# PSUM pool split, the accumulators of the expert loop and the spill-count table in the MoE part of a two-layer hybrid DiT kernel

A Trainium2 kernel in Tile, reviewed for correctness before it was run.

## The reference

~~~python
import jax, jax.numpy as jnp
from jax import lax
import numpy as np
D_MODEL = 1024
BATCH = 1
SEQ = 512
DEPTH = 2
GRID_W = 64
CTX_LEN = 256
A_GROUPS = 4
A_GROUP_DIM = 128
A_WIDTH = A_GROUPS * A_GROUP_DIM
B_WIDTH = 512
CONV_WIDTH = 31
CONV_PAD = (CONV_WIDTH - 1) // 2
AB_IN = A_WIDTH + 2 * B_WIDTH
AB_MIX = A_WIDTH + B_WIDTH
C_HEADS = 4
C_KV_HEADS = 2
C_GROUP = C_HEADS // C_KV_HEADS
C_HEAD_DIM = 128
C_WIDTH = C_HEADS * C_HEAD_DIM
C_KV_WIDTH = C_KV_HEADS * C_HEAD_DIM
D_HEADS = 4
D_NOPE = 128
D_ROPE = 64
D_V = 128
Q_LORA = 384
KV_LORA = 256
D_WIDTH = D_HEADS * D_V
CD_IN = C_WIDTH + 2 * C_KV_WIDTH + Q_LORA + KV_LORA + D_ROPE
CD_SPLITS = [C_WIDTH, C_WIDTH + C_KV_WIDTH, C_WIDTH + 2 * C_KV_WIDTH,
             C_WIDTH + 2 * C_KV_WIDTH + Q_LORA, C_WIDTH + 2 * C_KV_WIDTH + Q_LORA + KV_LORA]
CD_MIX = C_WIDTH + D_WIDTH
Q_BLOCK = 128
ROPE_THETA = 10000.0
N_GROUPS = 4
EXPERTS_PER_GROUP = 8
N_EXPERTS = N_GROUPS * EXPERTS_PER_GROUP
TOP_K = 2
EXPERT_FF = 512
EXPERT_BLOCK = 128
N_MOD = 6
RMS_EPS = 1e-6
MOD_INIT = 0.5
ROUTER_BIAS_INIT = 0.01
N_EVEN = (DEPTH + 1) // 2
N_ODD = DEPTH // 2
kernel_name = 'hybrid_fourier_conv_gqa_mla_hmoe_dit'
def rmsnorm(x, g):
    xf = x.astype(jnp.float32)
    y = xf * lax.rsqrt(jnp.mean(xf * xf, axis=-1, keepdims=True) + RMS_EPS)
    return y.astype(x.dtype) * g
def axial_rope_tables(row, col, dim):
    n_freq = dim // 4
    inv = ROPE_THETA ** (-jnp.arange(n_freq, dtype=jnp.float32) / n_freq)
    ang = jnp.concatenate([row[:, None] * inv[None, :], col[:, None] * inv[None, :]], axis=-1)
    return jnp.cos(ang), jnp.sin(ang)
def apply_rope(x, cos, sin):
    xf = x.astype(jnp.float32).reshape(x.shape[:-1] + (x.shape[-1] // 2, 2))
    xr, xi = xf[..., 0], xf[..., 1]
    c = cos[None, :, None, :]
    s = sin[None, :, None, :]
    out = jnp.stack([xr * c - xi * s, xr * s + xi * c], axis=-1)
    return out.reshape(x.shape).astype(x.dtype)
def block_attention(q, k, v, scale):
    b, s, kh, g, d = q.shape
    nb = s // Q_BLOCK
    qb = jnp.moveaxis(q.reshape(b, nb, Q_BLOCK, kh, g, d), 1, 0)
    def one_block(qblk):
        sc = jnp.einsum('bqhgd,bkhd->bhgqk', qblk, k).astype(jnp.float32) * scale
        p = jax.nn.softmax(sc, axis=-1).astype(v.dtype)
        return jnp.einsum('bhgqk,bkhe->bqhge', p, v)
    o = lax.map(one_block, qb)
    return jnp.moveaxis(o, 0, 1).reshape(b, s, kh, g, v.shape[-1])
def fourier_conv_mixer(h, w_in, conv_w, conv_b, conv_g, w_out):
    b, L, _ = h.shape
    p = h @ w_in
    pa, pu, pg = jnp.split(p, [A_WIDTH, A_WIDTH + B_WIDTH], axis=-1)
    fa = pa.astype(jnp.float32).reshape(b, L, A_GROUPS, A_GROUP_DIM)
    ya = jnp.fft.fft2(fa, axes=(1, 3), norm='ortho').real.reshape(b, L, A_WIDTH).astype(h.dtype)
    u = pu * jax.nn.sigmoid(pg)
    u = lax.conv_general_dilated(u, conv_w[:, None, :], (1,), [(CONV_PAD, CONV_PAD)],
                                 dimension_numbers=('NWC', 'WIO', 'NWC'),
                                 feature_group_count=B_WIDTH) + conv_b
    yb = jax.nn.silu(rmsnorm(u, conv_g))
    return jnp.concatenate([ya, yb], axis=-1) @ w_out
def cd_project(t, w_in, q_g, k_g, cq_g, ckv_g, w_uq, w_ukv):
    bt, L, _ = t.shape
    q, k, v, cq, ckv, kr = jnp.split(t @ w_in, CD_SPLITS, axis=-1)
    q = rmsnorm(q.reshape(bt, L, C_HEADS, C_HEAD_DIM), q_g)
    k = rmsnorm(k.reshape(bt, L, C_KV_HEADS, C_HEAD_DIM), k_g)
    v = v.reshape(bt, L, C_KV_HEADS, C_HEAD_DIM)
    qd = (rmsnorm(cq, cq_g) @ w_uq).reshape(bt, L, D_HEADS, D_NOPE + D_ROPE)
    kvd = (rmsnorm(ckv, ckv_g) @ w_ukv).reshape(bt, L, D_HEADS, D_NOPE + D_V)
    kd_rope = kr[:, :, None, :]
    return (q, k, v, qd[..., :D_NOPE], qd[..., D_NOPE:], kvd[..., :D_NOPE], kd_rope, kvd[..., D_NOPE:])
def cd_attend(q, qdn, qdr, k, v, kdn, kdr, vd):
    b, L = q.shape[:2]
    oc = block_attention(q.reshape(b, L, C_KV_HEADS, C_GROUP, C_HEAD_DIM), k, v, C_HEAD_DIM ** -0.5)
    qd = jnp.concatenate([qdn, qdr], axis=-1)[:, :, :, None, :]
    kd = jnp.concatenate([kdn, jnp.broadcast_to(kdr, kdn.shape[:-1] + (D_ROPE,))], axis=-1)
    od = block_attention(qd, kd, vd, (D_NOPE + D_ROPE) ** -0.5)
    return jnp.concatenate([oc.reshape(b, L, C_WIDTH), od.reshape(b, L, D_WIDTH)], axis=-1)
def attn_mla_mixer(h, hc, w_in, q_g, k_g, cq_g, ckv_g, w_uq, w_ukv, w_out, rope_c, rope_d, with_ctx_out):
    q, k, v, qdn, qdr, kdn, kdr, vd = cd_project(h, w_in, q_g, k_g, cq_g, ckv_g, w_uq, w_ukv)
    cq, ck, cv, cqdn, cqdr, ckdn, ckdr, cvd = cd_project(hc, w_in, q_g, k_g, cq_g, ckv_g, w_uq, w_ukv)
    q, k = apply_rope(q, *rope_c), apply_rope(k, *rope_c)
    qdr, kdr = apply_rope(qdr, *rope_d), apply_rope(kdr, *rope_d)
    cat = lambda a, b: jnp.concatenate([a, b], axis=1)
    y = cd_attend(q, qdn, qdr, cat(ck, k), cat(cv, v), cat(ckdn, kdn), cat(ckdr, kdr), cat(cvd, vd)) @ w_out
    yc = cd_attend(cq, cqdn, cqdr, ck, cv, ckdn, ckdr, cvd) @ w_out if with_ctx_out else None
    return y, yc
def routed_experts(h, e_idx, e_w, w_gate, w_up, w_down):
    n_tok, d = h.shape
    n_exp = w_gate.shape[0]
    n_asg = e_idx.shape[0] * e_idx.shape[1]
    n_blocks = (n_asg + n_exp * (EXPERT_BLOCK - 1) + EXPERT_BLOCK - 1) // EXPERT_BLOCK
    n_rows = n_blocks * EXPERT_BLOCK
    flat_e = e_idx.reshape(-1)
    flat_tok = jnp.arange(n_asg, dtype=jnp.int32) // e_idx.shape[1]
    flat_w = e_w.reshape(-1)
    order = jnp.argsort(flat_e)
    sorted_e = flat_e[order]
    counts = jnp.bincount(flat_e, length=n_exp)
    padded = (counts + EXPERT_BLOCK - 1) // EXPERT_BLOCK * EXPERT_BLOCK
    padded_end = jnp.cumsum(padded)
    start = jnp.cumsum(counts) - counts
    dest = (padded_end - padded)[sorted_e] + jnp.arange(n_asg, dtype=jnp.int32) - start[sorted_e]
    row_tok = jnp.full((n_rows,), n_tok, jnp.int32).at[dest].set(flat_tok[order])
    row_w = jnp.zeros((n_rows,), h.dtype).at[dest].set(flat_w[order])
    block_exp = jnp.minimum(jnp.searchsorted(padded_end, jnp.arange(n_blocks, dtype=jnp.int32) * EXPERT_BLOCK,
                                             side='right'), n_exp - 1)
    h_pad = jnp.concatenate([h, jnp.zeros((1, d), h.dtype)], axis=0)
    xb = h_pad[row_tok].reshape(n_blocks, EXPERT_BLOCK, d)
    def expert_block(args):
        xblk, e = args
        return (jax.nn.silu(xblk @ w_gate[e]) * (xblk @ w_up[e])) @ w_down[e]
    yb = lax.map(expert_block, (xb, block_exp)).reshape(n_rows, d)
    return jnp.zeros((n_tok + 1, d), h.dtype).at[row_tok].add(yb * row_w[:, None])[:n_tok]
def hier_moe(h, grp_w, grp_b, exp_w, exp_b, w_gate, w_up, w_down):
    n = h.shape[0]
    g_logit = (h @ grp_w).astype(jnp.float32) + grp_b.astype(jnp.float32)
    g_idx = jnp.argmax(g_logit, axis=-1).astype(jnp.int32)
    g_prob = jnp.take_along_axis(jax.nn.softmax(g_logit, axis=-1), g_idx[:, None], axis=-1)
    e_logit = ((h @ exp_w).astype(jnp.float32) + exp_b.astype(jnp.float32)).reshape(n, N_GROUPS, EXPERTS_PER_GROUP)
    e_logit = jnp.take_along_axis(e_logit, g_idx[:, None, None], axis=1)[:, 0]
    top_v, top_i = lax.top_k(e_logit, TOP_K)
    w = (g_prob * jax.nn.softmax(top_v, axis=-1)).astype(h.dtype)
    e_idx = g_idx[:, None] * EXPERTS_PER_GROUP + top_i.astype(jnp.int32)
    return routed_experts(h, e_idx, w, w_gate, w_up, w_down)
def setup_inputs(seed: int = 0) -> dict:
    key = jax.random.key(seed)
    ks = jax.random.split(key, 29)
    f32 = jnp.float32
    nrm = lambda k, shape, s: jax.random.normal(k, shape, f32) * s
    gain = lambda k, shape: 1.0 + 0.05 * jax.random.normal(k, shape, f32)
    ne, no = N_EVEN, N_ODD
    return {
        'x': nrm(ks[0], (BATCH, SEQ, D_MODEL), 1.0),
        'c': nrm(ks[1], (BATCH, D_MODEL), 1.0),
        'ctx': nrm(ks[2], (BATCH, CTX_LEN, D_MODEL), 1.0),
        'c_ctx': nrm(ks[3], (D_MODEL,), 1.0),
        'mod_w': nrm(ks[4], (DEPTH, D_MODEL, N_MOD * D_MODEL), MOD_INIT * D_MODEL ** -0.5),
        'mod_b': nrm(ks[5], (DEPTH, N_MOD * D_MODEL), 0.02),
        'norm_mix_g': gain(ks[6], (DEPTH, D_MODEL)),
        'norm_ffn_g': gain(ks[7], (DEPTH, D_MODEL)),
        'w_in_ab': nrm(ks[8], (ne, D_MODEL, AB_IN), D_MODEL ** -0.5),
        'conv_w': nrm(ks[9], (ne, CONV_WIDTH, B_WIDTH), CONV_WIDTH ** -0.5),
        'conv_b': nrm(ks[10], (ne, B_WIDTH), 0.02),
        'conv_norm_g': gain(ks[11], (ne, B_WIDTH)),
        'w_out_ab': nrm(ks[12], (ne, AB_MIX, D_MODEL), AB_MIX ** -0.5),
        'w_in_cd': nrm(ks[13], (no, D_MODEL, CD_IN), D_MODEL ** -0.5),
        'q_norm_g': gain(ks[14], (no, C_HEAD_DIM)),
        'k_norm_g': gain(ks[15], (no, C_HEAD_DIM)),
        'cq_norm_g': gain(ks[16], (no, Q_LORA)),
        'ckv_norm_g': gain(ks[17], (no, KV_LORA)),
        'w_uq': nrm(ks[18], (no, Q_LORA, D_HEADS * (D_NOPE + D_ROPE)), Q_LORA ** -0.5),
        'w_ukv': nrm(ks[19], (no, KV_LORA, D_HEADS * (D_NOPE + D_V)), KV_LORA ** -0.5),
        'w_out_cd': nrm(ks[20], (no, CD_MIX, D_MODEL), CD_MIX ** -0.5),
        'router_grp_w': nrm(ks[21], (DEPTH, D_MODEL, N_GROUPS), D_MODEL ** -0.5),
        'router_grp_b': nrm(ks[22], (DEPTH, N_GROUPS), ROUTER_BIAS_INIT),
        'router_exp_w': nrm(ks[23], (DEPTH, D_MODEL, N_EXPERTS), D_MODEL ** -0.5),
        'router_exp_b': nrm(ks[24], (DEPTH, N_EXPERTS), ROUTER_BIAS_INIT),
        'exp_w_gate': nrm(ks[25], (DEPTH, N_EXPERTS, D_MODEL, EXPERT_FF), D_MODEL ** -0.5),
        'exp_w_up': nrm(ks[26], (DEPTH, N_EXPERTS, D_MODEL, EXPERT_FF), D_MODEL ** -0.5),
        'exp_w_down': nrm(ks[27], (DEPTH, N_EXPERTS, EXPERT_FF, D_MODEL), EXPERT_FF ** -0.5),
        'final_norm_g': gain(ks[28], (D_MODEL,)),
    }
def reference(x, c, ctx, c_ctx, mod_w, mod_b, norm_mix_g, norm_ffn_g, w_in_ab, conv_w, conv_b,
              conv_norm_g, w_out_ab, w_in_cd, q_norm_g, k_norm_g, cq_norm_g, ckv_norm_g, w_uq, w_ukv,
              w_out_cd, router_grp_w, router_grp_b, router_exp_w, router_exp_b, exp_w_gate, exp_w_up,
              exp_w_down, final_norm_g):
    b, s, d = x.shape
    rows = s // GRID_W
    row_pos = jnp.repeat(jnp.arange(rows, dtype=jnp.float32), GRID_W)
    col_pos = jnp.tile(jnp.arange(GRID_W, dtype=jnp.float32), rows)
    rope_c = axial_rope_tables(row_pos, col_pos, C_HEAD_DIM)
    rope_d = axial_rope_tables(row_pos, col_pos, D_ROPE)
    silu_c = jax.nn.silu(c)
    silu_cc = jax.nn.silu(c_ctx)
    xc = ctx
    for layer in range(DEPTH):
        last = layer == DEPTH - 1
        j = layer // 2
        sh1, sc1, g1, sh2, sc2, g2 = jnp.split((silu_c @ mod_w[layer] + mod_b[layer])[:, None, :], N_MOD, axis=-1)
        csh1, csc1, cg1, csh2, csc2, cg2 = jnp.split(silu_cc @ mod_w[layer] + mod_b[layer], N_MOD)
        h = rmsnorm(x, norm_mix_g[layer]) * (1.0 + sc1) + sh1
        if layer % 2 == 0:
            ab = (w_in_ab[j], conv_w[j], conv_b[j], conv_norm_g[j], w_out_ab[j])
            x = x + g1 * fourier_conv_mixer(h, *ab)
            if not last:
                hc = rmsnorm(xc, norm_mix_g[layer]) * (1.0 + csc1) + csh1
                xc = xc + cg1 * fourier_conv_mixer(hc, *ab)
        else:
            hc = rmsnorm(xc, norm_mix_g[layer]) * (1.0 + csc1) + csh1
            y, yc = attn_mla_mixer(h, hc, w_in_cd[j], q_norm_g[j], k_norm_g[j], cq_norm_g[j], ckv_norm_g[j],
                                   w_uq[j], w_ukv[j], w_out_cd[j], rope_c, rope_d, not last)
            x = x + g1 * y
            if not last:
                xc = xc + cg1 * yc
        moe = (router_grp_w[layer], router_grp_b[layer], router_exp_w[layer], router_exp_b[layer],
               exp_w_gate[layer], exp_w_up[layer], exp_w_down[layer])
        h2 = rmsnorm(x, norm_ffn_g[layer]) * (1.0 + sc2) + sh2
        if last:
            x = x + g2 * hier_moe(h2.reshape(b * s, d), *moe).reshape(x.shape)
        else:
            hc2 = rmsnorm(xc, norm_ffn_g[layer]) * (1.0 + csc2) + csh2
            out = hier_moe(jnp.concatenate([h2.reshape(b * s, d), hc2.reshape(-1, d)], axis=0), *moe)
            x = x + g2 * out[: b * s].reshape(x.shape)
            xc = xc + cg2 * out[b * s:].reshape(xc.shape)
    return rmsnorm(x, final_norm_g)
_drawn_inputs = setup_inputs
def setup_inputs(seed=0):
    import zlib
    import numpy as np
    out = dict(_drawn_inputs(seed))
    spreads = {}
    factors = {'ctx': 4.324,
     'norm_mix_g': 3.568,
     'conv_b': 6.293,
     'conv_norm_g': 4.465,
     'q_norm_g': 8.0,
     'k_norm_g': 8.0,
     'cq_norm_g': 8.0,
     'ckv_norm_g': 8.0,
     'w_uq': 2.694,
     'router_grp_b': 5.956,
     'router_exp_b': 6.837}
    for name, (base, spread) in spreads.items():
        noise = np.random.default_rng([zlib.crc32(name.encode()), seed]).standard_normal(out[name].shape)
        drawn = base * np.exp(spread * noise) if base else spread * noise
        out[name] = __import__('jax').numpy.asarray(drawn.astype(out[name].dtype))
    for name, factor in factors.items():
        out[name] = (out[name] * factor).astype(out[name].dtype)
    return out
~~~

## The kernel before

This version deadlocked:

~~~text
DeadlockException: Deadlock detected!
Tile ring_482_3460 (needed by I-3461, InstDMACopy from kernel.py::870) is waiting for a slot of tag 'ring' of pool 'ring0' (bufs=7); all of that tag's slots are held by ring_335_2319, ring_336_2321, ring_337_2323, ring_338_2325, ring_339_2327, ring_340_2329, ring_418_2904.
Tile ps_430_3016 (needed by I-3006, BassTileConditionalBlock from kernel.py::1362) is waiting for a slot of tag 'ps' of pool 'psum' (bufs=7); only 1 of that tag's slots is held (by ps_419_2906), but this control-flow block can't start until as many are free as its body uses.
If the tiles on a line above must be live at the same time, raise bufs= for their tag or give some of them another tag.
  line 1613, in kernel: with tile.TileContext(nc) as tc, ExitStack() as ctx:
~~~

Parts that the change does not touch are left out, as marked.

~~~python
import math
from contextlib import ExitStack
import concourse.bass as bass
import concourse.tile as tile
from concourse import mybir
F32 = mybir.dt.float32
F32R = mybir.dt.float32r
BF = mybir.dt.bfloat16
I32 = mybir.dt.int32
AF = mybir.ActivationFunctionType
ALU = mybir.AluOpType
AX = mybir.AxisListType
PSUM = bass.MemoryType.PSUM
P = 128
D = 1024
KD = D // P
NX = 512
NC_ = 256
NT = NX + NC_
EPS = 1e-6
FF = 512
NE = 32
SEG = ((0, NX), (NX, NC_))
SEGX = ((0, NX),)
C_MIXG, C_FFNG, C_FING = 0, 16, 32
C_CONVB, C_CONVG = 40, 44
C_QG, C_KG, C_CQG, C_CKVG = 48, 49, 50, 53
C_TOK = 57
C_G4 = 63
C_E8 = 67
C_ODD = 75
C_BLK = 83
C_TKL = 95
C_Q0 = 55
NCOL = 101
K_ID, K_IOTA, K_TRI, K_PRM, K_I64 = 0, 128, 896, 1024, 1280
NCST = 1408
ORDER = (0, 2, 1, 3, 4, 6, 5, 8, 7, 9, 12, 13, 10, 11, 14, 15)
# ... lines 39 to 44 left out
            i = f(*a, **k)
            self.tc.keep_in_program_order(i)
            return i
        return run
class Kern:
    def __init__(self, ctx, tc, A, out):
        self.ctx, self.tc, self.nc, self.A, self.out = ctx, tc, tc.nc, A, out
        self.n = 0
        self.dbg = None
        self.bg = []
        self.manual = False
        self.turn, self.whole, self.fixed = 7, True, False
    def nm(self, s):
        self.n += 1
        return f"{s}_{self.n}"
    def ps(self, hold=False):
        self.turn += not hold
        if self.whole and not hold and self.turn % 8 == 0:
            return self.bank()
        return self.psum.tile([P, 512], F32, name=self.nm("ps"), tag="ps")
    def bank(self):
        return self.psg.tile([P, 512], F32, name=self.nm("psg"), tag="psg")
    def split(self, pool, src, shape, tag, eng="v", lo_tag=None, dep=None):
        nc = self.nc
        hi = pool.tile(list(shape), F32R, name=self.nm("hi"), tag=tag)
        lo = pool.tile(list(shape), F32R, name=self.nm("lo"), tag=lo_tag or tag)
        i = nc.scalar.activation(hi, src, AF.Copy)
        if dep is not None:
            self.after(i, dep.ins.name)
        if eng == "v":
            nc.vector.tensor_tensor(lo, src, hi, op=ALU.subtract)
        else:
            nc.gpsimd.tensor_tensor(lo, src, hi, op=ALU.subtract)
        return hi, lo
    def after(self, i, name):
        self.tc.add_manual_dep(i.ins, name, mybir.DependencyInfo(mybir.DependencyClass.NoSync, mybir.DependencyReason.DATA), reason="order on one engine")
    def exp_set(self):
        i = self.nc.scalar.preload_act_table_set("natural_log_exp_and_others")
        if not self.manual:
            self.tc.keep_in_program_order(i)
    def mm3(self, outs, lhs, rhss, start, stop):
        T = Pinned(self.tc, self.nc.tensor) if self.fixed else self.nc.tensor
        lh, ll = lhs
        n = len(outs)
        for o, (rh, rl) in zip(outs, rhss):
            T.matmul(o, lh, rh, start=start, stop=False)
        for o, (rh, rl) in zip(outs, rhss):
            T.matmul(o, lh, rl, start=False, stop=False)
        for o, (rh, rl) in zip(outs, rhss):
            T.matmul(o, ll, rh, start=False, stop=stop)
    def setup(self):
        nc, tc, A = self.nc, self.tc, self.A
        E = self.ctx.enter_context
        self.const = E(tc.tile_pool(name="const", bufs=1))
        self.psum = E(tc.tile_pool(name="psum", bufs=7, space=PSUM))
        self.psg = E(tc.tile_pool(name="psg", bufs=1, space=PSUM))
        c = self.const
        self.cc = c.tile([P, KD, 2], F32, name="cc")
        nc.sync.dma_start(out=self.cc, in_=A["cc"])
        self.XT = []
        for k in range(KD):
            t = c.tile([P, NT], F32, name=f"xt{k}")
            self.XT.append(t)
        for k in range(KD):
            nc.sync.dma_start(out=self.XT[k], in_=A["xT"][k])
        self.cols = c.tile([P, NCOL], F32, name="cols")
        nc.sync.dma_start(out=self.cols, in_=A["cols"])
        self.modb = c.tile([P, 2, 48], F32, name="modb")
        nc.sync.dma_start(out=self.modb, in_=A["modb"])
        self.ones = c.tile([P, P], F32, name="ones")
        nc.vector.memset(self.ones, 1.0)
        self.eps = c.tile([P, 1], F32, name="epsc")
        nc.vector.memset(self.eps, EPS * (D // P))
        self.cs = c.tile([P, KD, 32], F32, name="cs")
# ... lines 119 to 122 left out
        self.cst = c.tile([P, NCST], F32, name="cst")
        self.ident = self.cst[:, K_ID:K_ID + P]
        self.tri = c.tile([P, P], BF, name="tri")
        self.onesb = c.tile([P, P], BF, name="onesb")
        nc.vector.memset(self.onesb, 1.0)
        dp = self.ctx.enter_context(tc.tile_pool(name="dram", bufs=1, space=bass.MemoryType.DRAM))
        self.h2d = [dp.tile([NT + 1, D], F32, name="h2d0"), dp.tile([NX + 1, D], F32, name="h2d1")]
        self.yd = [dp.tile([2 * NT, D], F32, name="yd0"), dp.tile([2 * NX, D], F32, name="yd1")]
# ... lines 131 to 136 left out
    def mod_seq(self, pools, lvs, kc):
# ... lines 138 to 140 left out
        for s in range(0, len(q) + kc, kc):
            new = []
            for i, (l, v, k) in enumerate(q[s:s + kc]):
                pool, tag = pools[i % len(pools)]
                w = pool.tile([P, D], F32, name=self.nm("mw"), tag=tag)
                self.tc.keep_in_program_order(nc.sync.dma_start(out=w, in_=self.A["modw"][l, v, k // 2, :, k % 2]))
                new.append((l, v, k, w))
            for l, v, k, w in held:
                if k == 0:
                    po = self.ps(True)
                self.mod_mm(po, w, k, KD, pin=True)
                if k == KD - 1:
                    self.mod_fin(po, l, v, 0, KD)
# ... lines 154 to 164 left out
    def mod_fin(self, po, l, v, t0, nt, dep=None):
        nc = self.nc
        if (l, v) not in self.mod:
            self.mod[l, v] = self.const.tile([P, KD, 2], F32, name=f"mod{l}_{v}")
        tr = self.small.tile([P, 256], F32, name=self.nm("mtr"), tag="mtr")
        i = nc.vector.transpose(tr[:, :32 * nt], po[:, :32 * nt])
        if dep is not None:
            self.after(i, dep.ins.name)
        nc.vector.tensor_tensor(
            self.mod[l, v][:, t0:t0 + nt, :], tr[:, :32 * nt].rearrange("p (t v) -> p t v", v=32)[:, :, 0:2],
            self.modb[:, l, 8 * v + t0:8 * v + t0 + nt][:, :, None].to_broadcast([P, nt, 2]), op=ALU.add)
    def mod_vec_g(self, pool, l, v):
        po = self.ps(True)
        for k in range(KD):
            w = pool.tile([P, D], F32, name=self.nm("mw"), tag="stg")
# ... lines 180 to 184 left out
    def mod_scale(self, l, v, gcol, t0=0, nt=KD, a=None):
        nc = self.nc
        if a is None:
            a = self.const.tile([P, KD, 2], F32, name=f"amod{l}_{v}")
# ... lines 189 to 194 left out
    def rstd_g(self, pool, tag, src, segs, dim, more=0):
# ... lines 196 to 200 left out
        for pr in prs:
            sq = []
            for i in pr:
                s = pool.tile([P, n], F32, name=self.nm("sq"), tag=tag)
# ... lines 205 to 219 left out
    def rstd(self, *a):
        g = self.rstd_g(*a)
        while True:
            try:
                next(g)
# ... lines 225 to 237 left out
    def norm_split(self, pool, tag, r, a, sh, segs, ks=range(KD), hp=None, htag=None):
# ... lines 239 to 241 left out
        for k in [*ks, None]:
            if k is not None:
                t = pool.tile([P, n], F32, name=self.nm("nt"), tag=tag)
                hi = (hp or pool).tile([P, n], F32R, name=self.nm("hh"), tag=htag or tag)
                lo = (hp or pool).tile([P, n], F32R, name=self.nm("hl"), tag=htag or tag)
# ... lines 247 to 251 left out
            for lo_, t_, s, bias, hi_ in todo:
                nc.vector.scalar_tensor_tensor(lo_[:, s], t_[:, s], bias, hi_[:, s], op0=ALU.add, op1=ALU.subtract)
            if k is not None:
                todo = [(lo, t, slice(o, o + w), sh[:, k, v:v + 1], hi) for v, (o, w) in enumerate(segs)]
        return H
# ... lines 257 to 262 left out
    def out_proj_g(self, stg, wsp, name, kts, rhs, segs, gate, ngrp):
        nc = self.nc
        for mp in range(KD // 2):
            raw = stg.tile([P, 2 * 4 * P], F32, name=self.nm("wo"), tag="stg")
# ... lines 267 to 279 left out
    def phase_a(self):
        nc, tc, A = self.nc, self.tc, self.A
        rt = ExitStack()
        rtp = rt.enter_context(tc.tile_pool(name="rtA", bufs=8, side="right"))
        stg = rt.enter_context(tc.tile_pool(name="stgA", bufs=4, side="right"))
        wsp = rt.enter_context(tc.tile_pool(name="wspA", bufs=6, side="right"))
        with ExitStack() as es:
            E = es.enter_context
            self.small = E(tc.tile_pool(name="smallA", bufs=2))
            mwp = E(tc.tile_pool(name="mwA", bufs=2))
            uf = E(tc.tile_pool(name="ufA", bufs=3))
            up = E(tc.tile_pool(name="upA", bufs=1))
            act = E(tc.tile_pool(name="actA", bufs=16))
            r = self.rstd(act, "a3", self.XT, SEG, D)
            mods = self.mod_seq(((mwp, "mw"), (uf, "uh")), ((0, 2), (0, 3), (0, 4), (0, 5), (1, 0), (1, 1)), 2)
            H = []
            m01 = self.const.tile([P, 2, KD, 2], F32, name="mod0_01")
            for v in range(2):
                self.mod[0, v] = m01[:, v]
            a1 = self.const.tile([P, KD, 2], F32, name="amod0_1")
            mb01 = self.modb[:, 0, 0:2 * KD].rearrange("p (v t) -> p v t", v=2)
            spots = [(uf, "uh")] * 3 + [(mwp, "mw")] * 2
            def head(q):
                po = self.ps(True)
                t = slice(2 * q, 2 * q + 2)
                for k0 in range(0, KD, 2):
                    pool, tag = spots[(4 * q + k0 // 2) % 5]
                    w = pool.tile([P, 2, 512], F32, name=self.nm("mw"), tag=tag)
# ... lines 308 to 311 left out
                tr = self.small.tile([P, 256], F32, name=self.nm("mtr"), tag="mtr")
# ... lines 313 to 318 left out
            def chunk(c):
                raw = stg.tile([P, KD * P], F32, name=self.nm("wi"), tag="stg")
# ... lines 321 to 330 left out
            def proj(raw):
# ... lines 332 to 337 left out
                return pss
            self.fixed = True
            for _ in head(0):
                pass
# ... lines 342 to 362 left out
            LP = NX + 30 + NC_ + 30
            LO = LP - 30
            us = []
            for c in range(4):
# ... lines 367 to 373 left out
                sig = act.tile([P, NT], F32, name=self.nm("sig"), tag="a3")
# ... lines 375 to 378 left out
                u = up.tile([P, LP], F32, name=f"u{c}", tag="u", bufs=4)
# ... lines 380 to 384 left out
            for gp in range(2):
                for mm in range(2):
                    ps = proj(chunk(8 + 2 * gp + mm))
                    x = act.tile([P, NT], F32, name=self.nm("pa"), tag="a3")
# ... lines 389 to 391 left out
            dft = up.tile([P, P], F32, name="dft")
            nc.sync.dma_start(out=dft, in_=A["dftc"])
            CX, CC = [], []
            for t in range(4):
                CX.append(rtp.tile([P, 516], F32, name=self.nm("tx"), tag="rt"))
                nc.sync.dma_start(out=CX[t], in_=A["dftx"][t])
            for t in range(2):
                CC.append(act.tile([P, 512], F32, name=self.nm("tc"), tag="a3"))
                nc.sync.dma_start(out=CC[t], in_=A["dftt"][t])
            Y, U = [], []
            for g in range(4):
                if g:
                    next(mods, None)
                u = act.tile([P, 6, P], F32, name=self.nm("uf"), tag="a3")
                for t0, n in ((0, 4), (4, 2)):
                    po = self.ps()
                    for t in range(n):
                        nc.tensor.matmul(po[:, P * t:P * t + P], pa[g][:, P * (t0 + t):P * (t0 + t) + P], dft, start=True, stop=True)
                    nc.scalar.activation(u[:, t0:t0 + n, :], po[:, :P * n].rearrange("p (t n) -> p t n", t=n), AF.Copy)
                U.append(u)
            def fourier(outs, ts, n, T0):
                for i, t in enumerate(ts):
                    for o, q, u, cs in outs:
                        nc.tensor.matmul(o[:, :n], U[u][:, t, cs], T0[i][:, q * n:q * n + n], start=i == 0, stop=i == len(ts) - 1)
            mid = [self.ps(True) for _ in range(2)]
            for po, ts, n, tab in ((mid[0], range(4), 258, CX), (mid[1], range(4, 6), 256, CC)):
                fourier([(po[32 * g:32 * g + 1], 0, g, slice(64, 65)) for g in range(4)], ts, n, tab)
            half = slice(0, 64), slice(64, P)
            q0 = self.cols[64:P, C_Q0:C_Q0 + 1]
            for g in range(4):
# ... lines 422 to 426 left out
                qs = self.small.tile([64, 514], F32, name=self.nm("qs"), tag="qs")
                nc.scalar.activation(qs[:, 0:258], px[64:P, :258], AF.Identity, scale=q0)
                nc.scalar.activation(qs[:, 258:514], pc[64:P, :256], AF.Identity, scale=q0)
                y = act.tile([P, NT], F32, name=self.nm("yf"), tag="a3")
# ... lines 431 to 448 left out
            convw = up.tile([P, 4, 31], F32, name="convw")
            nc.sync.dma_start(out=convw, in_=A["convw"])
            cv = []
            for c in range(4):
                u, cw = us[c], convw[:, c, :]
                acc = act.tile([P, LO], F32, name=f"cv{c}", tag="a3c", bufs=4)
# ... lines 455 to 461 left out
            for q in range(2):
                sq = []
                for i in range(2):
                    s = act.tile([P, NT], F32, name=self.nm("sq"), tag="a3")
# ... lines 466 to 472 left out
            for c in range(4):
                z = act.tile([P, NT], F32, name=self.nm("z"), tag="a3")
                for (o, w), (o2, _) in zip(csl, SEG):
                    nc.vector.scalar_tensor_tensor(z[:, o2:o2 + w], cv[c][:, o:o + w], self.cols[:, C_CONVG + c:C_CONVG + c + 1], r[:, o2:o2 + w], op0=ALU.mult, op1=ALU.mult)
                zs = act.tile([P, NT], F32, name=self.nm("zs"), tag="a3")
# ... lines 478 to 482 left out
    def rstd_fin(self, pool, tag, pss, segs, dim):
        nc = self.nc
        n = segs[-1][0] + segs[-1][1]
        y = pool.tile([P, n], F32, name=self.nm("y0"), tag=tag)
        t = pool.tile([P, n], F32, name=self.nm("y2"), tag=tag)
# ... lines 488 to 495 left out
    def phase_c(self, pss):
        self.turn = 2
        nc, tc, A = self.nc, self.tc, self.A
        V, S, T = nc.vector, nc.scalar, nc.tensor
        rt = ExitStack()
        rtp = rt.enter_context(tc.tile_pool(name="rtC", bufs=8, side="right"))
        stg = rt.enter_context(tc.tile_pool(name="stgC", bufs=3, side="right"))
        wsp = rt.enter_context(tc.tile_pool(name="wspC", bufs=6, side="right"))
        with ExitStack() as es:
            E = es.enter_context
            pool = lambda n, b: E(tc.tile_pool(name=n, bufs=b, reuse_waits="tile"))
# ... lines 507 to 510 left out
            def wload(name, o, shape, dep=None):
                n = math.prod(shape)
                raw = stg.tile([P, n], F32, name=self.nm("wc"), tag="stg")
# ... lines 514 to 522 left out
            raw = stg.tile([P, KD * 64], F32, name="wkr", tag="stg")
            nc.sync.dma_start(out=raw, in_=A["w_kr"])
            raw = raw.rearrange("p (k n) -> p k n", k=KD)
            wkr = wsp.tile([P, KD, P], F32R, name="wkrs", tag="wsp")
# ... lines 527 to 529 left out
            H = self.norm_split(a3, "a3", r, a1, self.mod[1, 0], SEG)
            self.mod_fin(self.held, 1, 2, 0, KD, ended[1])
            rope = one.tile([P, 4, NX], F32, name="rope")
# ... lines 533 to 541 left out
            def grab(pool, tag, pss, segs):
                n = segs[-1][0] + segs[-1][1]
                t = pool.tile([P, n], F32, name=self.nm("gr"), tag=tag)
# ... lines 545 to 552 left out
            def rope_g(pool, tag, x, tab, blk):
                sw = pool.tile([P, NX], F32, name=self.nm("sw"), tag=tag)
# ... lines 555 to 562 left out
            def values_g(kts, w_of, src, out):
                for tp in range(3):
                    po = self.ps(True)
                    for tt in range(2):
                        s = slice((2 * tp + tt) * P, (2 * tp + tt + 1) * P)
# ... lines 568 to 570 left out
                    vh = one.tile([P, 512], F32R, name=self.nm("vh"), tag="v", bufs=8)
                    vl = one.tile([P, 512], F32R, name=self.nm("vl"), tag="v", bufs=8)
# ... lines 573 to 580 left out
            def score_unit(u):
# ... lines 582 to 584 left out
                if "qr" in u:
                    qr, (rh, rl), rows = u["qr"], u["kr"], u["rows"]
                    for p, (o, w) in zip(pss, SEG):
                        T.matmul(p[:, :w], qr[:, q], rh[:, o:o + w], start=True, stop=False)
                    for p, (o, w) in zip(pss, SEG):
                        T.matmul(p[:, :w], qr[rows, q], rl[rows, o:o + w], start=False, stop=False)
                self.mm3([p[:, :w] for p, (o, w) in zip(pss, SEG)], (qhi[:, q], qlo[:, q]),
                         [(khi[:, o:o + w], klo[:, o:o + w]) for (o, w) in SEG], "qr" not in u, True)
                st = self.small.tile([P, 8], F32, name=self.nm("st"), tag="st", bufs=4)
                for i, (p, (o, w)) in enumerate(zip(pss, SEG)):
                    V.tensor_reduce(st[:, i:i + 1], p[:, :w], axis=AX.X, op=ALU.max)
                V.tensor_scalar(st[:, 2:3], st[:, 0:1], st[:, 1:2], -u["scale"], op0=ALU.max, op1=ALU.mult)
                pr = a3.tile([P, NT], F32, name=self.nm("pr"), tag="a3")
# ... lines 598 to 605 left out
            def trans_unit(u):
                q2 = u["qt"] % 2
                hv = u["half"]
                if q2 == 0:
                    hv["pth"] = [a3.tile([P, 3, 256], F32R, name=self.nm("pth"), tag="a3") for _ in range(2)]
                    hv["ptl"] = [a3.tile([P, 3, 256], F32R, name=self.nm("ptl"), tag="a3") for _ in range(2)]
# ... lines 612 to 621 left out
            def value_unit(u):
                hv, out, qh = u["half"], u["out"], u["qt"] // 2
                if qh == 0:
                    op, ot = u["pool"]
                    out[:] = [op.tile([P, NX], F32R, name=self.nm("oo"), tag=ot) for _ in range(2)]
# ... lines 627 to 643 left out
            def step(u):
                if pipe and pipe[-1] is not None:
                    scale_unit(pipe[-1])
                if u is not None:
                    score_unit(u)
                pipe.append(u)
                if len(pipe) >= 3 and pipe[-3] is not None:
                    trans_unit(pipe[-3])
                if len(pipe) >= 4 and pipe[-4] is not None and pipe[-4]["qt"] % 2 == 1:
                    value_unit(pipe[-4])
            hd = lambda h: slice(P * h, P * h + P)
            KH, QH, VH = [None] * 2, [None] * 4, []
# ... lines 656 to 663 left out
            C = {}
# ... lines 665 to 669 left out
            kr = a3.tile([P, NT], F32, name="kr", tag="a3")
            krt = a3.tile([P, NT], F32, name="krt", tag="a3")
            wkr = ahead.pop(11)
            pss = [self.ps() for _ in SEG]
            for k in range(KD):
                for c in range(2 if k < KD - 1 else 1):
                    for p, (o, w) in zip(pss, SEG):
                        m = P - 64 * c
                        T.matmul(p[:m, :w], wkr[:, k, :m], H[k][c][:, o:o + w], start=k == 0 and c == 0, stop=k == KD - 1)
                if k == 0:
                    for p, (o, w) in zip(pss, SEG):
# ... lines 681 to 702 left out
            MH = [{} for _ in range(4)]
# ... lines 704 to 716 left out
            def mla_qr(hp):
# ... lines 718 to 721 left out
                for i in range(2):
                    own, other = slice(64 * i, 64 * i + 64), slice(64 - 64 * i, 128 - 64 * i)
                    t = a2.tile([P, NX], F32R, name=self.nm("qr"), tag="a2")
                    S.activation(t[own], x[own], AF.Copy)
                    V.tensor_tensor(t[other], x[own], t[own], op=ALU.subtract)
                    MH[2 * hp + i].update(qr=t, rows=own)
            def mla_v(hp):
                wh, wl = wload("w_uv", hp * 512, (2, 256))
                yield
                VD = []
# ... lines 732 to 737 left out
            def mla_kn(h):
# ... lines 739 to 741 left out
                CKV = C["CKV"]
# ... lines 743 to 745 left out
                nh = a3.tile([P, NT], F32R, name=self.nm("knh"), tag="a3")
                nl = a3.tile([P, NT], F32R, name=self.nm("knl"), tag="a3")
# ... lines 748 to 751 left out
            OG = [[None, None] for _ in range(4)]
            OM = [[None, None] for _ in range(4)]
# ... lines 754 to 782 left out
    def moe(self, l, segs, outp, rt, last=False):
        self.turn = 7 - l
        nc, tc, A = self.nc, self.tc, self.A
        V, S, T, G = nc.vector, nc.scalar, nc.tensor, nc.gpsimd
# ... lines 787 to 792 left out
        with ExitStack() as es:
            E = es.enter_context
            ring = E(tc.tile_pool(name=f"ring{l}", bufs=7, reuse_waits="tile"))
            wp = E(tc.tile_pool(name=f"moep{l}", bufs=1, reuse_waits="tile"))
            shared = [None]
            def slot(w=4096, dt=F32):
                return ring.tile([P, w], dt, name=self.nm("ring"), tag="ring")
            def keep(shape, dt=F32, tag=None, bufs=1, q=0):
                nm = self.nm("mk")
                if tag is None:
                    return wp.tile([P] + list(shape), dt, name=nm, tag=nm)
                if shared[0] is not None:
                    if (tag, q) not in shared[0]:
                        shared[0][tag, q] = wk.tile([P] + list(shape), dt, name=nm, tag=tag, bufs=bufs)
                    return shared[0][tag, q]
                return wk.tile([P] + list(shape), dt, name=nm, tag=tag, bufs=bufs)
# ... lines 809 to 845 left out
            def logit_shift():
                pcb = self.ps()
                for v in range(nv):
                    q = qv[:, v, :]
                    V.tensor_reduce(q, rws[v].rearrange("p k e -> p e k"), axis=AX.X, op=ALU.add)
                    V.tensor_tensor(q, q, rb, op=ALU.add)
                    T.matmul(pcb[:, 36 * v:36 * v + 36], self.ones, q, start=True, stop=True)
                V.tensor_copy(cb.rearrange("p v c -> p (v c)"), pcb[:, :36 * nv])
                off[0] = sm1
# ... lines 855 to 860 left out
            def load_parts():
# ... lines 862 to 866 left out
                for src in todo:
                    a = slot() if len(lq) % 8 != 6 or taken else spare[0].tile([P, 4096], F32, name=self.nm("ring"), tag="ring")
# ... lines 869 to 873 left out
            def load(k):
                for _ in range(k):
                    next(lg_, None)
            pG = self.ps(True)
            T.matmul(pG[:, :37 * nt], zb[:, 0:P], zb[:, :37 * nt], start=True, stop=False)
            G3 = pG[:, :37 * nt].rearrange("p (t c) -> p t c", c=37)
            def stats(k):
# ... lines 881 to 897 left out
            spare.append(E(tc.tile_pool(name=f"ringx{l}", bufs=1, reuse_waits="tile")))
            wk = E(tc.tile_pool(name=f"moew{l}", bufs=1, reuse_waits="tile"))
            xg = wk.tile([P, D], F32, name="xg")
            xs = wk.tile([P, D], F32, name="xs")
            hb = wk.tile([P, 2, 2, P], F32, name="hb")
            k3 = lambda t: t.rearrange("p (k c) -> p k c", k=KD)
            V, S, T, G = (Pinned(tc, e) for e in (nc.vector, nc.scalar, nc.tensor, nc.gpsimd))
# ... lines 905 to 916 left out
            def shift_rows(v, hh):
                po = self.ps()
                T.matmul(po, self.ones, dsh[v][:, 4 * hh:4 * hh + 4, :].rearrange("p k c -> p (k c)"), start=True, stop=True)
                return lambda: S.activation(shr[v][:, 512 * hh:512 * hh + 512], po, AF.Copy)
            tms = {}
            def token_major(t_):
                tm = keep([D], tag="y3", bufs=3)
                pos_ = []
                for hh in range(2):
                    po = self.ps()
                    for q in range(4):
# ... lines 928 to 930 left out
                        else:
                            T.matmul(po[:, P * q:P * q + P], self.XT[k][:, P * t_:P * t_ + P], da[vt(t_)][:, k, :], start=True, stop=True)
                    pos_.append(po)
                tms[t_] = (tm, pos_, [])
# ... lines 935 to 952 left out
            for z in (ssum,) if nv == 2 else (ssum, sqb):
                for t_ in range(nt):
                    T.matmul(G3[:, t_, 36:37], z[:, P * t_:P * t_ + P], self.ones[:, 0:1], start=False, stop=t_ == nt - 1 and (z is sqb or nv == 2))
            if nv == 2:
                sc1 = shift_rows(0, 1)
# ... lines 958 to 1015 left out
            O = keep([2, nt, 32], tag="xto")
# ... lines 1017 to 1027 left out
            RH = keep([2, nt, 192], BF)
# ... lines 1029 to 1031 left out
            if nv == 2:
                evac(2, 0, V)
            pr = self.ps(True)
            pc = self.ps(True)
            for t_ in range(nt):
                T.matmul(pc[:, :32], self.onesb, ob[:, t_, :], start=t_ == 0, stop=t_ == nt - 1)
            for t_ in range(nt):
                for q in range(t_):
                    T.matmul(pr[:, 32 * t_:32 * t_ + 32], self.onesb, ob[:, q, :], start=q == 0, stop=False)
                T.matmul(pr[:, 32 * t_:32 * t_ + 32], self.tri, ob[:, t_, :], start=t_ == 0, stop=True)
            for t_ in range(3, nt):
                if nv == 2:
# ... lines 1044 to 1084 left out
            def placed(c):
                po = self.ps()
                for q in range(2):
                    for t_ in range(nt):
                        T.matmul(po[:, :c.stop - c.start], oh[q][:, t_, :], RH[:, q, t_, c], start=t_ == 0 and q == 0, stop=t_ == nt - 1 and q == 1)
                return po
            pb = placed(slice(0, 64))
# ... lines 1092 to 1122 left out
            for j, (a, b) in enumerate(((ww, wl), (wl, ww), (ww, None))):
                V.tensor_copy(wb[:, j], a)
                if b is not None:
                    V.tensor_tensor(b, a, wb[:, j], op=ALU.subtract)
            for j in range(3):
# ... lines 1128 to 1149 left out
            def slot_weights():
                for q in range(2):
                    pw = self.ps()
                    T.matmul(pw[:, :32], self.cst[:, K_PRM + P * q:K_PRM + P * q + P], tb, start=True, stop=True)
                    V.tensor_copy(wd[:, q], pw[:, :32])
            cnt = keep([32])
            V.tensor_copy(cnt, pc[:, :32])
            nbf = keep([4, 32])
            ov = keep([32])
            V.tensor_tensor(ov, cnt, capf, op=ALU.subtract)
            bm = keep([32, 12], tag="S")
            V.tensor_tensor(bm, ov[:, :, None].to_broadcast([P, 32, 12]), ccol(C_BLK, 12, 32), op=ALU.is_gt)
            V.tensor_reduce(nbf[:, 0], bm, axis=AX.X, op=ALU.add)
            V.tensor_tensor(nbf[:, 1], cnt, capf, op=ALU.min)
            V.tensor_scalar(nbf[:, 1], nbf[:, 1], 64.0, None, op0=ALU.is_gt)
            two = lambda q: nbf[:, q].rearrange("p (a b) -> p a b", b=2)
            V.tensor_reduce(nbf[:, 3, 0:16], two(0), axis=AX.X, op=ALU.add)
            V.tensor_reduce(nbf[:, 2, 0:16], two(1), axis=AX.X, op=ALU.add)
            V.tensor_tensor(nbf[:, 2, 0:16], nbf[:, 2, 0:16], nbf[:, 3, 0:16], op=ALU.add)
            for p, r_ in enumerate(ORDER):
                G.tensor_copy(nbf[0:1, 2:4, 16 + p:17 + p], nbf[0:1, 2:4, r_:r_ + 1])
            nbi = keep([4, 32], I32)
            V.tensor_copy(nbi, nbf)
            G.memset(hs[:, 0:1], 0.0)
            V, S, T, G = nc.vector, nc.scalar, Pinned(tc, nc.tensor), nc.gpsimd
            self.whole = False
            rsk = rs.rearrange("p (k t) -> p k t", k=2)
            def spill_ids(cur, c):
                pq = self.ps()
                for q in range(2):
                    d = rsk[:, q]
                    if cur is not None:
                        d = keep([nt], tag="rd")
                        V.tensor_scalar(d, rsk[:, q], cur, None, op0=ALU.subtract)
                    x = keep([nt, P], BF, tag="Sx", bufs=2)
                    V.tensor_tensor(x, self.cst[:, K_I64:K_I64 + P][:, None, :].to_broadcast([P, nt, P]), bc(d, P), op=ALU.is_equal)
                    for t_ in range(nt):
                        r_ = RH[:, q, t_, :][:, c]
                        T.matmul(pq[:, :r_.shape[-1]], x[:, t_, :], r_, start=q == 0 and t_ == 0, stop=q == 1 and t_ == nt - 1)
                return pq
            def spill_cols(f, i, pq, w):
# ... lines 1191 to 1246 left out
            def down(W, ht):
# ... lines 1248 to 1252 left out
                return pd
            def place(dst, i, pd, add=True):
                for dh in range(2):
                    d, p = dst[64 * i:64 * i + 64, 512 * dh:512 * dh + 512], pd[64 * dh:64 * dh + 64, :]
# ... lines 1257 to 1298 left out
            def spill_rest(e, W, blocks, ys, direct):
# ... lines 1300 to 1302 left out
                with tc.For_i(0, blocks, 1):
# ... lines 1304 to 1307 left out
                    spill_gather(e, ii[:, 0])
                    if not direct:
                        spill_sel(so, half(e % 2), io[:, 0])
                    parts = spill_block(W, e, io[:, 1])
# ... lines 1312 to 1316 left out
            def token_rstd():
                sqs = [t[:, n * q:n * q + n] for t in (slot(), slot()) for q in range(4)]
                pss = [self.bank()] + [self.ps(True) for _ in segs[1:]]
                for p, (o, w) in zip(pss, segs):
                    T.matmul(p[:, :w], self.ones, self.eps.to_broadcast([P, w]), start=True, stop=False)
                def total(k, stop=False):
                    for p, (o, w) in zip(pss, segs):
# ... lines 1324 to 1332 left out
                total(5)
                total(7, True)
                if not last:
                    po = self.ps(True)
                    for k in range(KD):
                        self.mod_mm(po, early[k], k, KD, pin=True)
                    self.held = po
                return pss
# ... lines 1341 to 1357 left out
            def overflow(pos_, pr_, Ws, xt, y, ys, direct):
# ... lines 1359 to 1361 left out
                with tc.If(spills[pos_ % 8] > 0, label=f"ov{l}_{pr_}"):
# ... lines 1363 to 1367 left out
                    with tc.If(value(3, pr_, None) > 0, label=f"sp{l}_{pr_}"):
                        rs_ = [value(0, 2 * pr_ + i, 12) for i in range(2)]
                        so = None if direct else keep([n], F32R, tag="S")
                        for i in range(2):
                            e = 2 * pr_ + i
                            spill_gather(e, si[:, 0, e:e + 1])
                            if not direct:
                                clear(i, *ys)
                                spill_sel(so, half(i), sf[:, 0, e:e + 1])
                        for i in range(2):
                            e = 2 * pr_ + i
                            with tc.If(rs_[i] > 0):
# ... lines 1380 to 1382 left out
                                else:
                                    spill_split(e, parts, *ys)
                        if not direct:
                            spill_combine(slice(0, P), so, *ys)
                        for i in range(2):
# ... lines 1388 to 1399 left out
                v = stage[0][:, 2048 * (t_ % 2):2048 * (t_ % 2) + 2048].rearrange("p (q c) -> p q c", q=2)
                V.tensor_tensor(v[:, 0], v[:, 0], v[:, 1], op=ALU.add)
                for hh in range(2):
                    po = self.ps()
                    for q in range(4):
                        T.transpose(po[:, P * q:P * q + P], v[:, 0, P * (4 * hh + q):P * (4 * hh + q) + P], self.ident)
                    for q in range(4):
                        k = 4 * hh + q
                        x = self.XT[k][:, P * t_:P * t_ + P]
                        V.scalar_tensor_tensor(x, po[:, P * q:P * q + P], gate[:, k, vt(t_):vt(t_) + 1], x, op0=ALU.mult, op1=ALU.add)
                if t_ + 2 < nt:
                    read_back(t_ + 2)
            mc = lambda m: slice(P * m, P * m + P)
            xt = xpose(xg, slice(0, P), "xt", 2)
            gather(ORDER[1])
            load(1)
            pend, stage = None, []
            other = self.ps(True)
            pa = self.bank()
            gate_up(pa, weights(0)[0], xt, half(0), range(4))
            slot_weights()
            for p, r_ in enumerate(ORDER):
                direct = r_ % 4 < 2
                y = keep([D], tag="y3", bufs=3)
                ys = [xs] if direct else [keep([D], F32R, tag="y3", bufs=3) for _ in range(2)]
                G.memset(y[64:128], 0.0)
                W = weights(p)
                tc.mark_branch_hint_location(f"ov{l}_{r_}", "LikelyTaken", [mybir.EngineType.PE])
                if p == 12:
                    stage.append(spare[0].tile([P, 4096], F32, name=self.nm("ring"), tag="ring"))
                    for t_ in range(2):
                        read_back(t_)
                gate_up(pa, W[0], xt, half(0), range(4, KD))
                h = gated(pa, wd[:, 0, 2 * r_:2 * r_ + 1])
                if p > 12 and 2 * (p - 13) < nt:
                    merge(2 * (p - 13))
                gate_up(other, W[1], xt, half(1), range(2))
                ht = turned(h)
                if p == 0:
                    spill_table()
                if pend:
                    combine(range(4), *pend)
                gate_up(other, W[1], xt, half(1), range(2, 4))
                if pend:
                    combine(range(4, KD), *pend)
                place(y, 0, down(W[0], ht), False)
                overflow(p, r_, W, xt, y, ys, direct)
                load(4)
                if p == 15 and not last:
                    early = []
                    for q in range(2):
                        a = slot()
                        for j in range(2):
                            pin(nc.sync.dma_start(out=a[:, 2048 * j:2048 * j + 2048].rearrange("p (k n) -> p k n", k=2), in_=A["modw"][1, 2, 2 * q + j]))
                        early += [a[:, D * k:D * k + D] for k in range(4)]
                gate_up(other, W[1], xt, half(1), range(4, 6))
                own = xt
                if p < 15:
                    xt = xpose(xg, slice(0, P), "xt", 2)
                    if p < 14:
                        gather(ORDER[p + 2])
                gate_up(other, W[1], own, half(1), range(6, KD))
                if p == 11:
                    taken.append(1)
                else:
                    load(1)
                h = gated(other, wd[:, 1, 2 * r_ + 1:2 * r_ + 2])
                if p > 12 and 2 * (p - 13) + 1 < nt:
                    merge(2 * (p - 13) + 1)
                if p < 15:
                    pa = self.bank()
                    nw = weights(p + 1)[0]
                    gate_up(pa, nw, xt, half(0), range(2))
# ... lines 1473 to 1477 left out
                if direct:
                    scatter(y, yrow[:, r_:r_ + 1])
                    pend = None
                    continue
# ... lines 1482 to 1486 left out
                sel = keep([n], F32R, tag="S")
                V.tensor_scalar(sel, self.cst[:, K_IOTA:K_IOTA + n], idf[:, r_:r_ + 1], None, op0=ALU.is_equal)
                pend = ((lambda m, a=yh: a[:, mc(m)]), (lambda m, a=yl: a[:, mc(m)]), (lambda m, a=sel: a))
            self.exp_set()
            r = token_rstd()
            if last:
                finish(r)
            self.whole = True
            return r
def layout(i):
# ... lines 1497 to 1499 left out
    A = {}
# ... lines 1501 to 1538 left out
    W = np.asarray(i["w_in_cd"])[0]
# ... lines 1540 to 1573 left out
    gu = np.concatenate([g, u], 6)
    turn = np.arange(NE).reshape(4, 4, 2).transpose(1, 0, 2).reshape(NE)
    A["gu"] = f(gu[:, turn].transpose(0, 1, 2, 4, 3, 5, 6, 7)).reshape(2, NE, 2, P, 4096)
    A["dn"] = f(np.asarray(i["exp_w_down"])[:, turn].reshape(2, NE, 4, P, D).transpose(0, 1, 3, 2, 4)).reshape(2, NE, P, 4096)
    A["convw"] = f(np.asarray(i["conv_w"])[0].reshape(31, 4, P).transpose(2, 1, 0))
    w = kp(np.asarray(i["w_in_ab"])[0]).reshape(KD, P, 12, P).transpose(2, 1, 0, 3)
# ... lines 1580 to 1599 left out
def build(ctx, tc, A, out):
    k = Kern(ctx, tc, A, out)
    k.setup()
    r = k.moe(0, SEG, *k.phase_a())
    k.moe(1, SEGX, *k.phase_c(r), last=True)
def kernel(**inputs):
    import numpy as np
# ... lines 1607 to 1610 left out
    A = {n: nc.dram_tensor(n, a.shape, mybir.dt.from_np(a.dtype), kind="ExternalInput").ap() for n, a in arrays.items()}
    out = nc.dram_tensor("out", (KD, P, NX), F32, kind="ExternalOutput").ap()
# ... lines 1613 to 1618 left out
~~~

## The change

The expert loop starts the second expert's gate/up accumulation before the conditional overflow block, so that accumulator should no longer occupy a slot of the tag that the block needs whole. PSUM is re-divided into six rotating `ps` slots and two `psg` slots. `pa` and `other` both live in `psg`, with `other` taken anew each trip, and outside the loop every fourth rotating tile goes to `psg` to match the 6:2 split. The reordered spill counts are also written on all partitions, so the integer conversion of the whole table reads defined data.

~~~diff
--- before.py
+++ after.py
@@ -58,9 +58,9 @@
         self.n += 1
         return f"{s}_{self.n}"
     def ps(self, hold=False):
         self.turn += not hold
-        if self.whole and not hold and self.turn % 8 == 0:
+        if self.whole and not hold and self.turn % 4 == 0:
             return self.bank()
         return self.psum.tile([P, 512], F32, name=self.nm("ps"), tag="ps")
     def bank(self):
         return self.psg.tile([P, 512], F32, name=self.nm("psg"), tag="psg")
@@ -95,10 +95,10 @@
     def setup(self):
         nc, tc, A = self.nc, self.tc, self.A
         E = self.ctx.enter_context
         self.const = E(tc.tile_pool(name="const", bufs=1))
-        self.psum = E(tc.tile_pool(name="psum", bufs=7, space=PSUM))
-        self.psg = E(tc.tile_pool(name="psg", bufs=1, space=PSUM))
+        self.psum = E(tc.tile_pool(name="psum", bufs=6, space=PSUM))
+        self.psg = E(tc.tile_pool(name="psg", bufs=2, space=PSUM))
         c = self.const
         self.cc = c.tile([P, KD, 2], F32, name="cc")
         nc.sync.dma_start(out=self.cc, in_=A["cc"])
         self.XT = []
@@ -1166,9 +1166,9 @@
             V.tensor_reduce(nbf[:, 3, 0:16], two(0), axis=AX.X, op=ALU.add)
             V.tensor_reduce(nbf[:, 2, 0:16], two(1), axis=AX.X, op=ALU.add)
             V.tensor_tensor(nbf[:, 2, 0:16], nbf[:, 2, 0:16], nbf[:, 3, 0:16], op=ALU.add)
             for p, r_ in enumerate(ORDER):
-                G.tensor_copy(nbf[0:1, 2:4, 16 + p:17 + p], nbf[0:1, 2:4, r_:r_ + 1])
+                G.tensor_copy(nbf[:, 2:4, 16 + p:17 + p], nbf[:, 2:4, r_:r_ + 1])
             nbi = keep([4, 32], I32)
             V.tensor_copy(nbi, nbf)
             G.memset(hs[:, 0:1], 0.0)
             V, S, T, G = nc.vector, nc.scalar, Pinned(tc, nc.tensor), nc.gpsimd
@@ -1413,9 +1413,8 @@
             xt = xpose(xg, slice(0, P), "xt", 2)
             gather(ORDER[1])
             load(1)
             pend, stage = None, []
-            other = self.ps(True)
             pa = self.bank()
             gate_up(pa, weights(0)[0], xt, half(0), range(4))
             slot_weights()
             for p, r_ in enumerate(ORDER):
@@ -1432,8 +1431,9 @@
                 gate_up(pa, W[0], xt, half(0), range(4, KD))
                 h = gated(pa, wd[:, 0, 2 * r_:2 * r_ + 1])
                 if p > 12 and 2 * (p - 13) < nt:
                     merge(2 * (p - 13))
+                other = self.bank()
                 gate_up(other, W[1], xt, half(1), range(2))
                 ht = turned(h)
                 if p == 0:
                     spill_table()
~~~

## The check

The check is the build for the chip, then a run in the instruction-level simulator with its race detector on. The run must end, and the outputs must be finite and agree with the reference within bounds. The ways it can end:

A. it passes
B. a data race: two accesses to the same memory (SBUF, PSUM or DRAM) that nothing orders, a PSUM bank conflict among them
C. a semaphore race: a wait that different increments can meet, or an increment or clear that is not ordered with a wait and can change what the wait sees
D. deadlock or hang: instructions wait on each other for ever, whether the build finds the cycle, the simulator stops, or the run times out
E. NaN or inf turns up in an output or on the way
F. wrong values: finite, but they differ from the reference by more than the check allows
G. a read of memory that was never written or still holds another tile's data, or an access out of bounds
H. the build refuses the kernel: no space, an operand or instruction that the hardware rules do not allow, or a check of the builder such as low-precision accumulation
I. the chip stops the program with an error

## The review, before the run

**The old deadlock.** `other = self.ps(True)` was one tile for all sixteen trips. It was the single held `ps` slot while the `tc.If` in `overflow` wanted as many free as its body uses, evidently all seven. The ring line in the message follows from that: those seven weight tiles are released only after the block.

In the new code nothing tagged `ps` should be live across the block.
- The tiles from `slot_weights`, `turned`, `combine`, `merge` and `down`/`place` are all consumed by instructions written before `overflow`.
- `pc` ends at `V.tensor_copy(cnt, pc[:, :32])`.
- Later `ps` tiles cannot be first-written ahead of the body's own, so all six slots drain and the block can start.

**psg slots per trip.** First writes run pa(0), other(0), pa(1), other(1), and so on.
- other(p) needs a slot while pa(p) may still be held. other(p-1) ended at `h = gated(other, ...)`, before pa(p) was taken, so at most two are live.
- pa(p+1) reuses the slot that `gated(pa, ...)` freed.
- Inside the loop `self.whole = False`, so `ps()` never draws from `psg`.
- During the block `other` holds one of two slots. If the hidden body (`spill_block`, `gate_up` callers) took two tiles through `bank()`, the same deadlock would return on `psg`. Every visible use of `bank()` is `pa`, `other`, `token_rstd` or the `whole` branch of `ps()`.

**PSUM accumulation.** The group in `other` stays open over the conditional. `first_mm` clears bits only within its own bank and quadrants (the Trainium skill, PSUM page), and each tile here is a whole bank, so matmuls in the body cannot disturb it. A fresh tile per trip starts its own group with k range(2). The k ranges 0-2, 2-4, 4-6 and 6-8 cover KD = 8.

**Bank total.** 6 + 2 = 8 banks, each tile [P, 512] fp32 = 2 KiB. It fits.

**Rotation outside the loop.** Without holds, both splits reuse a bank after eight tiles. With h held tiles the `ps` side has 6-h slots against 7-h before, while `psg` takes one tile in four.
- With six consecutive tiles live and h = 1, four or five need `ps`, and five are available.
- With four live and h = 3 (`mid` plus a `mod_seq` accumulator), three need `ps`, and three are available.
- Seven live with h = 1 would fit only if two multiples of four fall in the window.

The place to distrust is the pinned `token_major`/`shift_rows` section, where evacuations come late and the `turn` offsets were chosen for modulo 8.

**Spill table.** `nbf[:, 0]` and `nbf[:, 1]` are full. Rows 2 and 3 have columns 0-15 from the reductions and 16-31 from the sixteen GpSimd copies. With `nbf[0:1, ...]` partitions 1-127 of columns 16-31 were never written, yet `V.tensor_copy(nbi, nbf)` read them. With `nbf[:, ...]` the table is fully written. Source and destination columns are disjoint, and Tile orders the Vector and GpSimd accesses.

**Ring.** Eight weight tiles are loaded before trip 0, then six per trip. Before trip 11 that is 74, and `load(4)` makes 78. The skipped load is index 78, and 78 % 8 = 6 is exactly the spare slot that `stage` takes at p = 12. Its previous tile, index 70, belongs to pair 11 and is done by then.

**Order of direct pairs.** Pairs with r_ % 4 < 2 are all finished by p = 11, before `read_back`.

**Numerics.** No arithmetic changes. Only slots and the extra partitions of the table do.

**Least trust.** Slot supply under the 6/2 split in the pinned router section, and any hidden `bank()` inside the overflow body.

A 0.62, B 0.03, C 0.01, D 0.17, E 0.02, F 0.06, G 0.05, H 0.03, I 0.01

Forecast: A.

## The result

The version passed the check.

## Why

**The earlier failure, in code order.** Before the expert loop of layer 0 come `load(1)` and, as the next tile after it, `other = self.ps(True)`. The adjacent names in the message, `ring_418_2904` and `ps_419_2906`, fit those two lines. Later, inside a trip, comes the conditional block of `overflow(p, r_, W, xt, y, ys, direct)`, and after it `load(4)`.

`other` was one tile for all sixteen trips, so its last reader lay beyond the block. The block wanted more free `ps` slots than the six that were left, and could not start. The ring wait follows. The seven holders are `ring_335` to `ring_340` and `ring_418`. With the eighth tile in the spare pool they are the weights loaded before the loop, and the block itself takes `W`. The load for `ring_482` therefore waited on weights that only progress past the block could free.

**Now.** `other = self.bank()` is still live across the block, but in tag `psg`. Every visible rotating `ps` tile in a trip is read before the block or first written after it. The block can thus find all six slots free. Had `other` moved into the loop but stayed `self.ps(True)`, one of six would again be held, and a body that uses all six would wait for ever.

**psg.** `h = gated(pa, ...)` stands before `other = self.bank()`, and `h = gated(other, ...)` stands before the next `pa = self.bank()`. If `gated` is the last reader, as the visible lines suggest, the lifetimes do not overlap in program order. The second slot then gives room for overlap. `self.whole = False` keeps `ps()` away from `psg` inside the loop.

**Banks.** Six and two tiles of [P, 512] fp32 fill the eight banks. Raising `psg` to two while leaving `psum` at seven would ask for nine.

**Open accumulation.** `other` starts before the block with `range(2)` and `range(2, 4)` and ends after it with `range(4, 6)` and `range(6, KD)`. It owns its bank, so a `start=True` matmul in the body cannot clear its written-bits.

**Rotation.** `self.turn % 4 == 0` matches six to two: without holds, each bank returns after eight tiles. Modulo 8 would send seven tiles of eight to only six slots. The pass shows that the supply also suffices in the pinned router section.

**Spill table.** `G.tensor_copy(nbf[:, 2:4, 16 + p:17 + p], ...)` writes columns 16–31 of rows 2 and 3 on every partition before `V.tensor_copy(nbi, nbf)` reads the whole table. With `nbf[0:1, ...]`, partitions 1–127 there had no visible writer. By the code, that form would have read bytes of `nbf` that nothing had written; it was not run, because the earlier version stopped at the build.

**Not settled.** The edits went in together, so no run separates them. Whether a smaller edit would do, for example only moving `other`, was not run. How many PSUM tiles the body uses, and which overflow branches the check's data took, is not shown.

## On a chip

The pass covers the branches that this input took; a conditional spill path that the data did not enter stays open for a chip run, which rests on the code's `tc.If` conditions. The Trainium skill's ScalarE page measures `exp` off by up to 165 ULP on the chip for inputs in [1,2). Nothing shown says how close the simulator's activations come to that, or whether a near tie in the router could fall the other way.

## The review in hindsight

The forecast was right. The deciding step was to find the single held `ps` slot in the old message, identify it as `other`, and then check the new tag separately: what `psg` holds during the block, and whether anything tagged `ps` stays live across it.

The `psg` bound was looser than the code allows. The review says "other(p) needs a slot while pa(p) may still be held" and settles for at most two live tiles. `gated(pa, ...)` precedes the first write of `other` in the same trip, so, if `gated` is the last reader, even one slot would serve the visible program order. Two slots cover either count, so the review's conclusion on `psg` stands.

The spill-table paragraph found the unwritten partitions and showed why the wider copy closes them. The router section, named as least trusted, was bounded by sample counts and not walked tile by tile; much of it is left out above, so that is no fault.

## What to carry to other kernels

When a build reports that a control-flow block cannot start, look for a tile of the block's tag that was taken before it and is read after it, even if only one slot is held. Moving that tile to another tag cures it only if the banks still add up, and if the new tag has a slot at each first write and, when the block starts, as many free as the block still needs of it; count both in code order. When a deadlock stopped the earlier build, no later fault had a chance to show, so check the partition range of each partial write against the reads of the whole tile as well.
